# A change to a kernel

A Trainium2 kernel in Tile. Each change is traced through the code before it is run; then its result is given, and at the end why.

## The inputs

From the reference program:

~~~python
D_MODEL = 1024
BATCH = 1
SEQ = 512
DEPTH = 2
DEC_BATCH = 1
DEC_SEQ = 256
PAST_LEN = 128
N_MIXERS = 2
N_FOURIER_LAYERS = (DEPTH + 1) // 2
N_GDN_LAYERS = DEPTH // 2
FNET_GROUP_DIM = 128
FNET_GROUPS = D_MODEL // FNET_GROUP_DIM
GDN_HEAD_DIM = 128
GDN_HEADS = D_MODEL // GDN_HEAD_DIM
GDN_QK_DIM = GDN_HEADS * GDN_HEAD_DIM
GDN_V_DIM = GDN_HEADS * GDN_HEAD_DIM
GDN_QKV_DIM = 2 * GDN_QK_DIM + GDN_V_DIM
GDN_PROJ_DIM = GDN_QKV_DIM + GDN_V_DIM + 4 * GDN_HEADS
CONV_K = 5
CHUNK = 64
FFN_DIM = ((8 * D_MODEL + 3 * 256 - 1) // (3 * 256)) * 256
EPS = 1e-6
kernel_name = 'hybrid_fnet_gdn_adaln_encoder'
_drawn_inputs = setup_inputs
def setup_inputs(seed: int = 0) -> dict:
    key = jax.random.key(seed)
    ks = jax.random.split(key, 24)
    D = D_MODEL
    def nrm(k, shape, scale):
        return jax.random.normal(k, shape, jnp.float32) * scale
    dt = jnp.exp(jax.random.uniform(ks[13], (N_GDN_LAYERS, 2, GDN_HEADS), jnp.float32,
                                    minval=math.log(1e-3), maxval=math.log(1e-1)))
    return {
        'x_prompt': nrm(ks[0], (BATCH, SEQ, D), 1.0),
        'x_sample': nrm(ks[1], (DEC_BATCH, DEC_SEQ, D), 1.0),
        'c_prompt': nrm(ks[2], (BATCH, D), 1.0),
        'c_sample': nrm(ks[3], (DEC_BATCH, D), 1.0),
        'ada_w': nrm(ks[4], (DEPTH, D, 6 * D), 0.5 * D ** -0.5),
        'ada_b': nrm(ks[5], (DEPTH, 6 * D), 0.02),
        'norm_mix_g': 1.0 + nrm(ks[6], (DEPTH, D), 0.02),
        'norm_ffn_g': 1.0 + nrm(ks[7], (DEPTH, D), 0.02),
        'fnet_w': nrm(ks[8], (N_FOURIER_LAYERS, D, D), D ** -0.5),
        'fnet_b': nrm(ks[9], (N_FOURIER_LAYERS, D), 0.02),
        'gdn_w_in': nrm(ks[10], (N_GDN_LAYERS, D, GDN_PROJ_DIM), D ** -0.5),
        'gdn_conv_w': nrm(ks[11], (N_GDN_LAYERS, CONV_K, GDN_QKV_DIM), CONV_K ** -0.5),
        'gdn_a_log': jnp.log(jax.random.uniform(ks[12], (N_GDN_LAYERS, 2, GDN_HEADS), jnp.float32,
                                                minval=1.0, maxval=16.0)),
        'gdn_dt_bias': dt + jnp.log(-jnp.expm1(-dt)),
        'gdn_norm_g': 1.0 + nrm(ks[14], (N_GDN_LAYERS, GDN_HEAD_DIM), 0.02),
        'gdn_w_out': nrm(ks[15], (N_GDN_LAYERS, GDN_V_DIM, D), GDN_V_DIM ** -0.5),
        'ffn_w_gu': nrm(ks[16], (DEPTH, D, 2 * FFN_DIM), D ** -0.5),
        'ffn_w_down': nrm(ks[17], (DEPTH, FFN_DIM, D), FFN_DIM ** -0.5),
        'final_ada_w': nrm(ks[18], (D, 2 * D), 0.5 * D ** -0.5),
        'final_ada_b': nrm(ks[19], (2 * D,), 0.02),
        'final_norm_g': 1.0 + nrm(ks[20], (D,), 0.02),
    }
def setup_inputs(seed=0):
    import zlib
    import numpy as np
    out = dict(_drawn_inputs(seed))
    spreads = {}
    factors = {'norm_mix_g': 7.861,
     'norm_ffn_g': 7.021,
     'fnet_b': 8.0,
     'gdn_norm_g': 25.971,
     'final_norm_g': 9.345,
     'final_ada_b': 2.966}
    for name, (base, spread) in spreads.items():
        noise = np.random.default_rng([zlib.crc32(name.encode()), seed]).standard_normal(out[name].shape)
        drawn = base * np.exp(spread * noise) if base else spread * noise
        out[name] = __import__('jax').numpy.asarray(drawn.astype(out[name].dtype))
    for name, factor in factors.items():
        out[name] = (out[name] * factor).astype(out[name].dtype)
    return out
~~~

## The kernel

This version passes the check below. Parts that the changes do not touch are left out, as marked.

~~~python
import math
from contextlib import ExitStack
import numpy as np
import concourse.bass as bass
import concourse.tile as tile
from concourse import mybir
from concourse._compat import with_exitstack
F32 = mybir.dt.float32
F32R = mybir.dt.float32r
AF = mybir.ActivationFunctionType
ALU = mybir.AluOpType
AX = mybir.AxisListType
PSUM = bass.MemoryType.PSUM
DRAM = bass.MemoryType.DRAM
P = 128
D = 1024
KC = D // P
S0, S1 = 512, 256
T = S0 + S1
NT = T // P
SEGS = ((0, S0), (S0, S1))
FFN = 2816
HC = FFN // P
H = 8
EPS = 1e-6
PARTS = ((0, 8), (8, 7), (15, 7))
NEV0, NEV1 = S0 // 4 + 1, S1 // 4 + 1
BASE = 16
LEVELS = (16, 32, 64)
UN = (P + 1) * P
LANES = NT * P // BASE
LSTEP = BASE * (P + 1)
NEGBIG = -1e30
HOP = 1200.0
LEAD = 6000.0
_TAB = {}
def _tables():
    cols = {}
    parts = []
    def add(name, a):
        cols[name] = (sum(p.shape[1] for p in parts), a.shape[1])
        parts.append(a.astype(np.float32))
    i = np.arange(P)
    ph = 2 * np.pi * ((i[:, None] * i[None, :]) % P) / P
    add("cosd", np.cos(ph))
    add("sind", np.sin(ph))
    for g, s in ((0, S0), (1, S1)):
        sc = 1.0 / math.sqrt(s * P)
        for kt in range(s // 2 // P):
            t = kt * P + i
            for par in (0, 1):
                cs = np.arange(par, s // 2 + 1, 2)
                ss = np.arange(par if par else 2, s // 2, 2)
                a = 2 * np.pi * ((t[:, None] * cs[None, :]) % s) / s
                b = 2 * np.pi * ((t[:, None] * ss[None, :]) % s) / s
                add(f"seq{g}_{kt}_{par}", np.concatenate([np.cos(a) * sc, np.sin(b) * sc], 1))
    fcols = sum(p.shape[1] for p in parts)
    tri = np.triu(np.ones((P, P)))
    add("tri", tri)
    add("trl", tri.T)
    for b in LEVELS:
        add(f"L{b}", (((i[:, None] // (2 * b)) == (i[None, :] // (2 * b))) & ((i[:, None] // b) != (i[None, :] // b))))
    for b in LEVELS:
        even = ((i // b) % 2 == 0)[:, None]
        add(f"A{b}", np.where(even, tri, tri.T))
        add(f"B{b}", np.where(even, tri.T, tri))
    e16 = np.zeros((P, BASE * BASE))
    e16[:] = np.eye(BASE).reshape(1, -1)
    add("eye16", e16)
    tab = np.concatenate(parts, 1)
    _TAB.update(cols=cols, fcols=fcols, tab=np.ascontiguousarray(tab), n=tab.shape[1])
_tables()
COLS = _TAB["cols"]
FCOLS = _TAB["fcols"]
GCOLS = _TAB["n"] - FCOLS
DBG = {}
@with_exitstack
# ... lines 78 to 81 left out
):
    nc = tc.nc
    V, A_, G = nc.vector, nc.scalar, nc.gpsimd
    const = ctx.enter_context(tc.tile_pool(name="const", reuse_waits="tile", bufs=1))
    wpool = ctx.enter_context(tc.tile_pool(name="wpool", reuse_waits="tile", bufs=2))
    hpool = ctx.enter_context(tc.tile_pool(name="hpool", reuse_waits="tile", bufs=1))
    dram = ctx.enter_context(tc.tile_pool(name="dram", reuse_waits="tile", bufs=1, space=DRAM))
    def dbg(name, tiles):
        if name in DBG:
            for c, t in enumerate(tiles):
                nc.sync.dma_start(DBG[name][c], t)
    ident = const.tile([P, P], F32, name="ident")
    nc.sync.dma_start(ident, ident_d)
    ones = const.tile([P, P], F32, name="ones")
    V.memset(ones, 1.0)
    eps = const.tile([P, 1], F32, name="eps")
    V.memset(eps, EPS)
    lnq = const.tile([P, 1], F32, name="lnq")
    V.memset(lnq, -0.5 * math.log(P))
    def mm(out, lhsT, rhs, start=True, stop=True, **kw):
        nc.tensor.matmul(out, lhsT, rhs, start=start, stop=stop, **kw)
    def ln_exp_tables(after):
        with tc.issue_after(after.ins):
            return nc.scalar.preload_act_table_set("natural_log_exp_and_others")
    def load_block(w2d, k0, kc, m0):
        stg = wpool.tile([P, KC, P], F32, name="stg", bufs=2)
        nc.sync.dma_start(stg[:, :kc, :], w2d[k0 * P : (k0 + kc) * P, m0 : m0 + P].rearrange("(k p) n -> p k n", p=P))
        wh = wpool.tile([P, KC, P], F32R, name="wh")
        with tc.high_priority():
            A_.copy(wh[:, :kc, :], stg[:, :kc, :])
        wl = wpool.tile([P, KC, P], F32R, name="wl")
        with tc.high_priority():
            V.tensor_tensor(wl[:, :kc, :], stg[:, :kc, :], wh[:, :kc, :].bitcast(F32), ALU.subtract)
        return wh, wl
    def product(pool, w, ah, al, kc, tick=None):
        wh, wl = w
        out = []
        for g, (lo, ln) in enumerate(SEGS):
            ps = pool.tile([P, ln], F32, name=f"pr{g}", bufs=2 - g if pool.name == "ppr1" else None)
            for k in range(kc):
                for n, (a, b) in enumerate(((wh, ah), (wh, al), (wl, ah))):
                    mm(ps, a[:, k, :], b[k][:, lo : lo + ln], start=(k == 0 and n == 0), stop=(k == kc - 1 and n == 2))
                if tick:
                    tick(ln * 3 * 0.425)
            out.append(ps)
        return out
    def split_to(ah, al, src, eng=None):
        A_.copy(ah, src)
        (eng or V).tensor_tensor(al, src, ah.bitcast(F32), ALU.subtract)
    hh = [hpool.tile([P, T], F32R, name=f"hh{c}") for c in range(KC)]
    hl = [hpool.tile([P, T], F32R, name=f"hl{c}") for c in range(KC)]
    modT = const.tile([P, 14, KC, 2], F32, name="modT")
    biasT = const.tile([P, 14 * KC], F32, name="biasT")
    gT = const.tile([P, 50], F32, name="gT")
    cwT = const.tile([P, 120], F32, name="cwT")
    csT = const.tile([P, KC, 32], F32, name="csT")
    amod = const.tile([P, 5, KC, 2], F32, name="amod")
    def setup(ps_sm, wk):
        c16 = wk.tile([16, P], F32, name="c16")
# ... lines 141 to 143 left out
        rows = wk.tile([P, P], F32, name="rows")
        nc.sync.dma_start(rows[0:96, :], ada_b.rearrange("l (s p) -> (l s) p", p=P))
        nc.sync.dma_start(rows[96:112, :], final_ada_b.rearrange("(s p) -> s p", p=P))
        rows2 = wk.tile([P, P], F32, name="rows2")
# ... lines 148 to 152 left out
        rows3 = wk.tile([P, P], F32, name="rows3")
        nc.sync.dma_start(rows3[0:120, :], gdn_conv_w.rearrange("l d (s p) -> (l d s) p", p=P))
        V.memset(csT, 0.0)
        pt = ps_sm.tile([P, 512], F32, name="sm")
# ... lines 157 to 164 left out
    def ada(s, ps_sm, apool):
        w2d, c0 = (ada_w[s // 6], (s % 6) * D) if s < 12 else (final_ada_w, (s - 12) * D)
        ps = ps_sm.tile([P, 512], F32, name="sm")
        for k in range(KC):
            at = apool.tile([P, D], F32, name="at", bufs=3)
# ... lines 170 to 173 left out
        av = apool.tile([P, 256], F32, name="av", bufs=1)
        V.tensor_copy(av, ps[:, 0:256])
        pt = ps_sm.tile([P, 512], F32, name="sm")
# ... lines 177 to 184 left out
    SH, SC = (0, 3, 6, 9, 12), (1, 4, 7, 10, 13)
    GATE = (2, 5, 8, 11)
    GOFF = (0, 16, 8, 24, 32)
    def make_amod(n):
        V.scalar_tensor_tensor(amod[:, n], modT[:, SC[n]], 1.0,
                               gT[:, GOFF[n] : GOFF[n] + KC].unsqueeze(2).to_broadcast([P, KC, 2]), ALU.add, ALU.mult)
    def rms_scale(xs, psp, wk, load):
        acc = None
        for c in range(KC):
            sq = wk.tile([P, T], F32, name="sq", bufs=3)
# ... lines 195 to 199 left out
        rs = wk.tile([P, T], F32, name="rs", bufs=1)
        if load:
            ins = ln_exp_tables(ins)
        for g, (lo, ln) in enumerate(SEGS):
            ps = psp.tile([P, ln], F32, name=f"pr{g}")
# ... lines 205 to 209 left out
    def modulated(n, c, x, rs, wk):
        t = wk.tile([P, T], F32, name="nt", bufs=2)
        for g, (lo, ln) in enumerate(SEGS):
            V.scalar_tensor_tensor(t[:, lo : lo + ln], x[:, lo : lo + ln], amod[:, n, c, g : g + 1], rs[:, lo : lo + ln],
                                   ALU.mult, ALU.mult)
        return t
    def norm_h(n, xs, psp, wk, load=True):
        make_amod(n)
        rs = rms_scale(xs, psp, wk, load)
        for c in range(KC):
            t = modulated(n, c, xs[c], rs, wk)
            for g, (lo, ln) in enumerate(SEGS):
                sh = modT[:, SH[n], c, g : g + 1]
                A_.activation(hh[c][:, lo : lo + ln], t[:, lo : lo + ln], AF.Identity, bias=sh)
                V.scalar_tensor_tensor(hl[c][:, lo : lo + ln], t[:, lo : lo + ln], sh, hh[c][:, lo : lo + ln].bitcast(F32),
                                       ALU.add, ALU.subtract)
    def residual(x, ps, gate, m):
        for g, (lo, ln) in enumerate(SEGS):
            V.scalar_tensor_tensor(x[:, lo : lo + ln], ps[g], modT[:, gate, m, g : g + 1], x[:, lo : lo + ln],
                                   ALU.mult, ALU.add)
    def ffn(l, xs, psp, wk, between):
        wgu, wdn = ffn_w_gu[l], ffn_w_down[l]
        for c0, cn in PARTS:
            gh, gl = [], []
            for i in range(cn):
                m = c0 + i
                pg = product(psp, load_block(wgu, 0, KC, m * P), hh, hl, KC)
                sg = wk.tile([P, T], F32, name="sg", bufs=2)
# ... lines 238 to 242 left out
                ah = wk.tile([P, T], F32R, name=f"gh{i}", bufs=1)
                al = wk.tile([P, T], F32R, name=f"gl{i}", bufs=1)
# ... lines 245 to 252 left out
    xd = dram.tile([KC, P, T], F32, name="xd")
    with ExitStack() as l0:
        xpool = l0.enter_context(tc.tile_pool(name="xpool0", reuse_waits="tile", bufs=1))
        xs = [xpool.tile([P, T], F32, name=f"x{c}") for c in range(KC)]
        apool = l0.enter_context(tc.tile_pool(name="apool", reuse_waits="tile", bufs=1))
        psm = l0.enter_context(tc.tile_pool(name="psm0", reuse_waits="tile", bufs=2, space=PSUM))
        with ExitStack() as fs:
            pbig = fs.enter_context(tc.tile_pool(name="pbig0", reuse_waits="tile", bufs=3, space=PSUM))
            fp = fs.enter_context(tc.tile_pool(name="fp", reuse_waits="tile", bufs=1))
            wk = fs.enter_context(tc.tile_pool(name="fwk", reuse_waits="tile", bufs=2))
            xt = fp.tile([P, NT, D], F32, name="xt")
# ... lines 264 to 266 left out
            ftab = fp.tile([P, FCOLS], F32, name="ftab")
            nc.sync.dma_start(ftab, tab_d[:, :FCOLS])
            setup(psm, wk)
            ss = fp.tile([P, NT], F32, name="ss")
            for j in range(NT):
                junk = wk.tile([P, D], F32, name="junk", bufs=1)
# ... lines 273 to 276 left out
            xe = [fp.tile([P, D], F32, name=f"xe{i}") for i in range(3)]
            xo = [fp.tile([P, D], F32, name=f"xo{i}") for i in range(3)]
            for i, (a, b) in enumerate(pairs):
                xb = wk.tile([P, D], F32, name="junk", bufs=1)
# ... lines 281 to 287 left out
            for c in range(KC):
                pt = pbig.tile([P, 1024], F32, name="big")
# ... lines 290 to 292 left out
                ps = pbig.tile([P, 1024], F32, name="big")
# ... lines 294 to 301 left out
                pc = wk.tile([P, NC0 + NC1], F32, name="pc")
                sn = wk.tile([P, S0 // 2 + S1 // 2 - 2], F32, name="sn")
# ... lines 304 to 315 left out
                pf = pbig.tile([P, 1024], F32, name="big")
# ... lines 317 to 320 left out
                ts_ = wk.tile([P, NC0 + NC1 - 4], F32, name="ts_")
                A_.copy(ts_, pf[:, 512 : 512 + NC0 + NC1 - 4])
                mx = wk.tile([P, T], F32, name="mx")
# ... lines 324 to 329 left out
        with ExitStack() as fs:
            fp = fs.enter_context(tc.tile_pool(name="fp2", reuse_waits="tile", bufs=1))
            ppr = fs.enter_context(tc.tile_pool(name="ppr0", reuse_waits="tile", bufs=2, space=PSUM))
            ada(2, psm, apool)
            gb = fp.tile([P, KC, 2], F32, name="gb")
# ... lines 335 to 343 left out
        with ExitStack() as fs:
            wk = fs.enter_context(tc.tile_pool(name="wk0", reuse_waits="tile", bufs=1))
            ppr = fs.enter_context(tc.tile_pool(name="ppr0b", reuse_waits="tile", bufs=2, space=PSUM))
# ... lines 347 to 349 left out
            def between():
                cnt[0] += 1
                if todo and cnt[0] % 4 == 1:
                    ada(todo.pop(0), psm, apool)
# ... lines 354 to 360 left out
    ogd = dram.tile([H, P, T], F32, name="ogd")
    xe = dram.tile([KC, P, T], F32, name="xe")
    gcd = dram.tile([NT * 16, P], F32, name="gcd")
    with ExitStack() as gs:
        ga = gs.enter_context(tc.tile_pool(name="ga", reuse_waits="tile", bufs=1))
        gp = gs.enter_context(tc.tile_pool(name="gp", reuse_waits="tile", bufs=1))
        dgp = gs.enter_context(tc.tile_pool(name="dgp", reuse_waits="tile", bufs=2, space=DRAM))
        psm = gs.enter_context(tc.tile_pool(name="psm1", reuse_waits="tile", bufs=3, space=PSUM))
        pax = gs.enter_context(tc.tile_pool(name="pax1", reuse_waits="tile", bufs=2, space=PSUM))
        ppr = gs.enter_context(tc.tile_pool(name="ppr1", reuse_waits="tile", bufs=1, space=PSUM))
        win = gdn_w_in[0]
        gtab = gp.tile([P, GCOLS], F32, name="gtab")
        nc.sync.dma_start(gtab, tab_d[:, FCOLS:])
        def mask(name, n=1):
            o, w = COLS[name]
            o -= FCOLS
            m = gtab[:, o : o + w]
            return m if n == 1 else m.unsqueeze(1).to_broadcast([P, n, w])
        def work(name="wa", bufs=2):
            return ga.tile([P, T + 2], F32, name=name, bufs=bufs)
        al = gp.tile([P, 16], F32, name="al")
        nc.sync.dma_start(al, gdn_a_log[0].rearrange("a h -> (a h)").partition_broadcast(P))
        dtb = gp.tile([P, 16], F32, name="dtb")
# ... lines 384 to 388 left out
        for g, (lo, ln) in enumerate(SEGS):
            A_.copy(abT[:, lo : lo + ln], pab[g])
        abk = gp.tile([P, NT, 32], F32, name="uu")
        for j in range(NT):
            pt = psm.tile([P, 512], F32, name="sm")
# ... lines 394 to 396 left out
        lg = gp.tile([P, NT, 32], F32, name="rl")
        A_.activation(lg, abk, AF.Abs)
        A_.activation(lg, lg, AF.Exp, scale=-1.0)
        A_.activation(lg, lg, AF.Ln, bias=1.0)
        gg = gp.tile([P, NT, 16], F32, name="tmp")
        V.scalar_tensor_tensor(gg, abk[:, :, 0:16], 0.0, lg[:, :, 0:16], ALU.max, ALU.add)
        V.scalar_tensor_tensor(gg, gg, -1.0, al.unsqueeze(1).to_broadcast([P, NT, 16]), ALU.mult, ALU.mult)
        ngml = gp.tile([P, NT, 16], F32, name="ngml")
        V.scalar_tensor_tensor(ngml, abk[:, :, 16:32], 0.0, lg[:, :, 16:32], ALU.min, ALU.subtract)
        gc = gp.tile([P, NT, 16], F32, name="gc")
        pt = psm.tile([P, 512], F32, name="sm")
# ... lines 408 to 411 left out
        V.tensor_copy(gc[:, :, 8:16], pt[:, 48:96].rearrange("p (t h) -> p t h", h=8))
        V.tensor_tensor(ngml, ngml, gc, ALU.subtract)
        tot = gp.tile([P, NT, 16], F32, name="tot")
        V.tensor_copy(tot, pt[:, 96:192].rearrange("p (t h) -> p t h", h=16))
        kds = gp.tile([P, NT, 16], F32, name="kds")
        V.tensor_tensor(kds, tot, ngml, ALU.add)
        A_.activation(kds, kds, AF.Exp)
        A_.activation(tot, tot, AF.Exp)
        neg = gp.tile([P, NT, 16], F32, name="neg")
        A_.activation(neg, gc, AF.Exp)
        V.tensor_scalar(neg, neg, -1.0, None, ALU.mult)
        pt = psm.tile([P, 512], F32, name="sm")
        nc.tensor.transpose(pt[:96, :P], gc.rearrange("p t h -> p (t h)"), ident)
        gcr = gp.tile([96, P], F32, name="xx", bufs=4)
        V.tensor_copy(gcr, pt[:96, :P])
        nc.sync.dma_start(gcd, gcr)
        gcd_v = gcd.rearrange("(t d h) i -> h d t i", d=2, h=8)
        def dram_full(t):
            return bass.AP(t.tensor, t.offset, [[P, P], [UN, NT], [1, P]])
        def dram_lanes(t):
            return bass.AP(t.tensor, t.offset, [[LSTEP, LANES], [P, BASE], [1, BASE]])
        solved = [dgp.tile([NT * UN], F32, name=f"solved{i}", bufs=1) for i in range(2)]
        zero = work()
        V.memset(zero[:, :T], 0.0)
        for i in range(2):
            nc.sync.dma_start(dram_full(solved[i]), zero[:, :T].rearrange("p (t i) -> p t i", i=P))
        o16 = COLS["eye16"][0] - FCOLS
        eye16 = gtab[:LANES, o16 : o16 + BASE * BASE]
        def silu_factor(e, src, eng):
            eng.tensor_scalar(e, src, -44.0, None, ALU.max)
            A_.activation(e, e, AF.Exp, scale=-1.0)
            A_.activation(e, e, AF.Ln, bias=1.0)
            A_.activation(e, e, AF.Exp, scale=-1.0)
        other = {"gen": None, "credit": 0.0, "need": 0.0}
        def tick(ns):
            other["credit"] += ns
            while other["gen"] is not None and other["credit"] >= other["need"]:
                other["credit"] -= other["need"]
                advance()
        def advance():
            try:
                other["need"] = next(other["gen"])
            except StopIteration:
                other["gen"] = None
        def start(gen):
            drain()
            other.update(gen=gen, credit=0.0, need=0.0)
        def drain():
            while other["gen"] is not None:
                advance()
        pad = ga.tile([P, T + 6], F32, name="pad")
# ... lines 463 to 465 left out
        def conv_block(h, which, pool, tag, bufs):
            wb = load_block(win, 0, KC, which * D + h * P)
            pq = product(ppr, wb, hh, hl, KC, tick)
            with tc.high_priority():
                A_.copy(pad[:, 2 : 2 + S0], pq[0])
                A_.copy(pad[:, S0 + 4 : T + 4], pq[1])
            acc = work()
            for d in range(5):
                wc = cwT[:, d * 24 + which * 8 + h : d * 24 + which * 8 + h + 1]
                if d == 0:
                    V.tensor_scalar(acc, pad[:, d : d + T + 2], wc, None, ALU.mult)
                else:
                    V.scalar_tensor_tensor(acc, pad[:, d : d + T + 2], wc, acc, ALU.mult, ALU.add)
            e = work("we")
            silu_factor(e, acc, G)
            out = pool.tile([P, T], F32, name=tag, bufs=bufs)
            V.tensor_tensor(out[:, :S0], acc[:, :S0], e[:, :S0], ALU.mult)
            V.tensor_tensor(out[:, S0:], acc[:, S0 + 2 :], e[:, S0 + 2 :], ALU.mult)
            return out
        def feat_norm(src, scale, bias, pool, sq, rs):
            A_.activation(sq, src, AF.Square)
            for lo, ln in SEGS:
                ps = pool.tile([P, 512], F32, name="ax" if pool is pax else "sm")
                mm(ps[:, :ln], ones, sq[:, lo : lo + ln])
                if pool is pax:
                    tick(ln * 1.67)
                A_.activation(rs[:, lo : lo + ln], ps[:, :ln], AF.Ln, bias=eps, scale=scale)
            A_.activation(rs, rs, AF.Exp, scale=-0.5, bias=bias)
            return rs
        def tiles6(ap):
            return ap.rearrange("p (t i) -> p t i", i=P)
        NB = 3
        def pairwise(lhs, rhs, done, transpose=False):
            for b0 in range(0, NT, NB):
                pt = pax.tile([P, 512], F32, name="ax")
                for i in range(NB):
                    sl = slice((b0 + i) * P, (b0 + i + 1) * P)
                    o = pt[:, i * P : (i + 1) * P]
                    if transpose:
                        nc.tensor.transpose(o, lhs[:, sl], ident)
                    else:
                        mm(o, lhs[:, sl], rhs[:, sl])
                done(b0, tiles6(pt[:, : NB * P]))
                tick(NB * 215.0)
        def token_major(src, name):
            out = gp.tile([P, NT, P], F32, name=name, bufs=2)
            pairwise(src, None, lambda b0, ps: A_.copy(out[:, b0 : b0 + NB], ps), transpose=True)
            return out
        def both(ap, n=NT):
            return ap.unsqueeze(1).to_broadcast([P, 2, n, P])
        def prepare(h):
            def col(t, d, j):
                return t[:, j, d * 8 + h : d * 8 + h + 1]
            pm = gp.tile([P, 2, NT, P], F32, name="pm", bufs=2)
            for d in range(2):
                nc.sync.dma_start(pm[:, d], gcd_v[h, d].partition_broadcast(P))
            kT = conv_block(h, 1, gp, "kT", 2)
            qd = gp.tile([P, 2, NT, P], F32, name="qd", bufs=2)
            A_.activation(qd, pm, AF.Exp)
            for d in range(2):
                G.affine_select(pm[:, d], pm[:, d], pattern=[[0, NT], [1 - 2 * d, P]], compare_op=ALU.is_ge, fill=NEGBIG,
                                base=0, channel_multiplier=2 * d - 1)
                for j in range(NT):
                    A_.activation(pm[:, d, j], pm[:, d, j], AF.Exp, bias=col(ngml, d, j))
            at = gp.tile([P, NT, P], F32, name="at", bufs=2)
            V.tensor_tensor(at, pm[:, 0], pm[:, 1], ALU.add)
            qT = conv_block(h, 0, ga, "qT", 1)
            rs = feat_norm(kT, 1.0, 0.0, pax, work()[:, :T], work("we")[:, :T])
            V.tensor_tensor(kT, kT, rs, ALU.mult)
            vT = conv_block(h, 2, ga, "vT", 1)
            pairwise(kT, kT, lambda b0, ps: V.tensor_tensor(at[:, b0 : b0 + NB], ps, at[:, b0 : b0 + NB], ALU.mult))
            atd = dgp.tile([NT * UN], F32, name="atd")
            nc.sync.dma_start(dram_full(atd), at)
            cc = solve(h, atd)
            rs = feat_norm(qT, 1.0, lnq, pax, work()[:, :T], work("we")[:, :T])
            V.tensor_tensor(qT, qT, rs, ALU.mult)
            V.tensor_tensor(qd, qd, both(tiles6(qT)), ALU.mult)
            kk = token_major(kT, "kk")
            wb = load_block(win, 0, KC, 3 * D + h * P)
            pz = product(ppr, wb, hh, hl, KC, tick)
            e = work("we")[:, :T]
            zs = gp.tile([P, T], F32, name="zs", bufs=2)
            with tc.high_priority():
                for g, (lo, ln) in enumerate(SEGS):
                    A_.copy(zs[:, lo : lo + ln], pz[g])
            silu_factor(e, zs, G)
            V.tensor_tensor(zs, e, zs, ALU.mult)
            vk = token_major(vT, "vk")
            pairwise(kT, qT, lambda b0, ps: V.tensor_tensor(pm[:, :, b0 : b0 + NB], both(ps, NB), pm[:, :, b0 : b0 + NB], ALU.mult))
            return pm, qd, at, cc, kT, kk, vk, zs
        def solve(h, atd):
            uu = gp.tile([LANES, 2, BASE * BASE], F32, name="uu")
            nc.sync.dma_start(uu[:, 0].rearrange("p (a b) -> p a b", b=BASE), dram_lanes(atd))
            V.tensor_copy(uu[:, 1], uu[:, 0][:, ::-1])
            u4 = uu.rearrange("p d (a b) -> p d a b", b=BASE)
            rl = gp.tile([LANES, 2, BASE * BASE], F32, name="rl")
            V.tensor_copy(rl, eye16.unsqueeze(1).to_broadcast([LANES, 2, BASE * BASE]))
            r4 = rl.rearrange("p d (a b) -> p d a b", b=BASE)
            tmp = gp.tile([LANES, BASE * BASE // 2], F32, name="tmp")
            for k in range(BASE - 1):
                n = BASE - 1 - k
                sh = [LANES, 2, k + 1, n]
                t = tmp[:, : 2 * (k + 1) * n].rearrange("p (d a b) -> p d a b", d=2, a=k + 1)
                V.tensor_tensor(t, r4[:, :, : k + 1, k : k + 1].to_broadcast(sh), u4[:, :, k : k + 1, k + 1 :].to_broadcast(sh), ALU.mult)
                V.tensor_tensor(r4[:, :, : k + 1, k + 1 :], r4[:, :, : k + 1, k + 1 :], t, ALU.subtract)
            V.tensor_tensor(uu[:, 0], rl[:, 0], rl[:, 1][:, ::-1], ALU.add)
            V.tensor_tensor(uu[:, 0], uu[:, 0], eye16, ALU.subtract)
            nc.sync.dma_start(dram_lanes(solved[h % 2]), uu[:, 0].rearrange("p (a b) -> p a b", b=BASE))
            cc = gp.tile([P, NT, P], F32, name="cc", bufs=2)
            nc.sync.dma_start(cc, dram_full(solved[h % 2]))
            return cc
        def invert(h, at, cc):
            rr = gp.tile([P, 2, NT, P], F32, name="rr")
            halves = range(0, NT, NB)
            yield LEAD
            for lv in LEVELS:
                r1, r2, ps = {}, {}, {}
                for b0 in halves:
                    cm = cc[:, b0 : b0 + NB]
                    r1[b0] = gp.tile([P, NB, P], F32, name="r1", bufs=2)
                    r2[b0] = gp.tile([P, NB, P], F32, name="r2", bufs=2)
                    V.tensor_tensor(r1[b0], cm, mask(f"A{lv}", NB), ALU.mult)
                    G.tensor_tensor(r2[b0], cm, mask(f"B{lv}", NB), ALU.mult)
                yield HOP
                t1 = {}
                for b0 in halves:
                    pt = psm.tile([P, 512], F32, name="sm")
                    for i in range(NB):
                        nc.tensor.transpose(pt[:, i * P : (i + 1) * P], r1[b0][:, i], ident)
                    t1[b0] = gp.tile([P, NB, P], F32, name="t1", bufs=2)
                    A_.copy(t1[b0], tiles6(pt[:, : NB * P]))
                yield HOP
                zz = {}
                for b0 in halves:
                    pt = psm.tile([P, 512], F32, name="sm")
                    for i in range(NB):
                        mm(pt[:, i * P : (i + 1) * P], at[:, b0 + i], t1[b0][:, i])
                    zz[b0] = gp.tile([P, NB, P], F32, name="r1", bufs=2)
                    V.tensor_tensor(zz[b0], tiles6(pt[:, : NB * P]), mask(f"L{lv}", NB), ALU.mult)
                yield HOP
                for b0 in halves:
                    cm = cc[:, b0 : b0 + NB]
                    pt = psm.tile([P, 512], F32, name="sm")
                    for i in range(NB):
                        mm(pt[:, i * P : (i + 1) * P], zz[b0][:, i], r2[b0][:, i])
                    V.tensor_tensor(cm, cm, tiles6(pt[:, : NB * P]), ALU.subtract)
            for b0 in halves:
                for d in range(2):
                    G.affine_select(rr[:, d, b0 : b0 + NB], cc[:, b0 : b0 + NB], pattern=[[0, NB], [1 - 2 * d, P]],
                                    compare_op=ALU.is_ge, fill=0.0, base=0, channel_multiplier=2 * d - 1)
            return rr
        def scan(h, pm, qd, at, cc, kT, kk, vk, zs):
            def col(t, d, j):
                return t[:, j, d * 8 + h : d * 8 + h + 1]
            rr = yield from invert(h, at, cc)
            st = gp.tile([P, 2, NT, P], F32, name="st")
            yy = gp.tile([P, 2, NT, P], F32, name="yy")
            orders = ((0, (0, 1, 2, 3)), (1, (3, 2, 1, 0)), (0, (4, 5)), (1, (5, 4)))
            for stp in range(4):
                live = [(d, od, od[stp]) for d, od in orders if stp < len(od)]
                xx, yk = {}, {}
                if stp:
                    yield HOP
                for d, od, j in live:
                    if stp == 0:
                        xx[d, j] = vk[:, j]
                    else:
                        pk = psm.tile([P, 512], F32, name="sm")
                        mm(pk[:, :P], kT[:, j * P : (j + 1) * P], st[:, d, j])
                        xx[d, j] = gp.tile([P, P], F32, name="xx", bufs=4)
                        V.scalar_tensor_tensor(xx[d, j], pk[:, :P], col(neg, d, j), vk[:, j], ALU.mult, ALU.add)
                yield HOP
                for d, od, j in live:
                    py = psm.tile([P, 512], F32, name="sm")
                    mm(py[:, :P], rr[:, d, j], xx[d, j])
                    if stp + 1 < len(od):
                        yk[d, j] = gp.tile([P, P], F32, name="yk", bufs=4)
                        A_.activation(yk[d, j], py[:, :P], AF.Copy, scale=col(kds, d, j))
                    A_.copy(yy[:, d, j], py[:, :P])
                if yk:
                    yield HOP
                for d, od, j in live:
                    if stp + 1 == len(od):
                        continue
                    jn = od[stp + 1]
                    pu = psm.tile([P, 512], F32, name="sm")
                    mm(pu[:, :P], kk[:, j], yk[d, j])
                    if stp == 0:
                        A_.copy(st[:, d, jn], pu[:, :P])
                    else:
                        V.scalar_tensor_tensor(st[:, d, jn], st[:, d, j], col(tot, d, j), pu[:, :P], ALU.mult, ALU.add)
            yield HOP
            firsts = {(d, od[0]) for d, od in orders}
            ob = gp.tile([P, T], F32, name="ob")
            for b0 in range(0, NT, NB):
                po = psm.tile([P, 512], F32, name="sm")
                for j in range(b0, b0 + NB):
                    ops = []
                    for d in range(2):
                        if (d, j) not in firsts:
                            ops.append((st[:, d, j], qd[:, d, j]))
                        ops.append((yy[:, d, j], pm[:, d, j]))
                    for i, (a, b) in enumerate(ops):
                        mm(po[:, (j - b0) * P : (j - b0 + 1) * P], a, b, start=(i == 0), stop=(i == len(ops) - 1))
                A_.copy(ob[:, b0 * P : (b0 + NB) * P], po[:, : NB * P])
            flat = "p t i -> p (t i)"
            sq = gp.tile([P, NT, P], F32, name="sqo").rearrange(flat)
            yield 2 * HOP
            rs = feat_norm(ob, 1.0 / P, 0.0, psm, sq, gp.tile([P, 2, NT, P], F32, name="rr")[:, 0].rearrange(flat))
            V.scalar_tensor_tensor(ob, ob, gT[:, 48:49], rs, ALU.mult, ALU.mult)
            V.tensor_tensor(zs, ob, zs, ALU.mult)
            nc.sync.dma_start(ogd[h], zs)
        with tc.manual_schedule(engines={mybir.EngineType.PE}):
            ready = prepare(0)
            for h in range(1, H):
                start(scan(h - 1, *ready))
                ready = prepare(h)
            start(scan(H - 1, *ready))
            for h in range(H - 1):
                ob = work()[:, :T]
                nc.sync.dma_start(ob, ogd[h])
                split_to(hh[h], hl[h], ob)
            for m in range(KC):
                po = product(ppr, load_block(gdn_w_out[0], 0, H - 1, m * P), hh, hl, H - 1, tick)
                xm = work("we")[:, :T]
                nc.sync.dma_start(xm, xd[m])
                residual(xm, po, GATE[2], m)
                nc.sync.dma_start(xe[m], xm)
            drain()
    with ExitStack() as l1:
        xpool = l1.enter_context(tc.tile_pool(name="xpool1", reuse_waits="tile", bufs=1))
        xs = [xpool.tile([P, T], F32, name=f"x{c}") for c in range(KC)]
        ppr = l1.enter_context(tc.tile_pool(name="ppr2", reuse_waits="tile", bufs=2, space=PSUM))
        pbig = l1.enter_context(tc.tile_pool(name="pbig2", reuse_waits="tile", bufs=2, space=PSUM))
        for c in range(KC):
            nc.sync.dma_start(xs[c], xe[c])
        wk = l1.enter_context(tc.tile_pool(name="wk1", reuse_waits="tile", bufs=1))
        ob = wk.tile([P, T], F32, name="ol")
# ... lines 704 to 709 left out
        norm_h(3, xs, ppr, wk, False)
        ffn(1, xs, ppr, wk, lambda: None)
        dbg("x4", xs)
        make_amod(4)
        rs = rms_scale(xs, ppr, wk, True)
        for c in range(KC):
            t = modulated(4, c, xs[c], rs, wk)
            for g, (lo, ln) in enumerate(SEGS):
                A_.activation(t[:, lo : lo + ln], t[:, lo : lo + ln], AF.Identity, bias=modT[:, SH[4], c, g : g + 1])
            pt = pbig.tile([P, 1024], F32, name="big")
            for j in range(NT):
                nc.tensor.transpose(pt[:, j * P : (j + 1) * P], t[:, j * P : (j + 1) * P], ident)
            yt = wk.tile([P, NT, P], F32, name="yt", bufs=2)
# ... lines 723 to 726 left out
_INS = ['x_prompt', 'x_sample', 'c_prompt', 'c_sample', 'ada_w', 'ada_b', 'norm_mix_g', 'norm_ffn_g', 'fnet_w', 'fnet_b',
        'gdn_w_in', 'gdn_conv_w', 'gdn_a_log', 'gdn_dt_bias', 'gdn_norm_g', 'gdn_w_out', 'ffn_w_gu', 'ffn_w_down',
        'final_ada_w', 'final_ada_b', 'final_norm_g']
_OUTS = [((1, S0, D), 'float32'), ((1, S1, D), 'float32')]
def kernel(**inputs):
# ... lines 732 to 737 left out
    for name, a in host:
        arrays[f"in_{name}_dram"] = a
        args.append(nc.dram_tensor(f"in_{name}_dram", a.shape, mybir.dt.from_np(a.dtype), kind="ExternalInput").ap())
    for i, (shape, dtype) in enumerate(_OUTS):
        args.append(nc.dram_tensor(f"out_{i}_dram", shape, mybir.dt.from_np(np.dtype(dtype)), kind="ExternalOutput").ap())
# ... lines 743 to 747 left out
~~~

## The check

Each version is built for the chip and then run in the instruction-level simulator with its race detector on. The run must end, and the outputs must be finite and agree with the reference within bounds. A version can fail by a data race, a semaphore race, a deadlock, NaN or inf, wrong values, a read of memory that it has not written, or a refusal by the build. The simulator fills memory that was never written with NaN and refuses most reads of bytes that still belong to an earlier tile. Tile gives a tile its slot at its first write; tiles of one tag take their slots in the order in which the code first writes them, while other ready work may be reordered; a deadlock over slots is found when the kernel is built.

## Change 1, to the kernel above

~~~diff
--- before.py
+++ after.py
@@ -1,3 +1,4 @@
+import heapq
 import math
 from contextlib import ExitStack
 import numpy as np
@@ -31,8 +32,9 @@
 LANES = NT * P // BASE
 LSTEP = BASE * (P + 1)
 NEGBIG = -1e30
-HOP = 1200.0
-LEAD = 6000.0
+HOP = 1150.0
+PLACES = (16500.0, 19000.0, 24500.0, 27500.0, 33000.0)
+SCAN = 35000.0
 _TAB = {}
 def _tables():
     cols = {}
@@ -59,7 +61,8 @@
     add("tri", tri)
     add("trl", tri.T)
     for b in LEVELS:
-        add(f"L{b}", (((i[:, None] // (2 * b)) == (i[None, :] // (2 * b))) & ((i[:, None] // b) != (i[None, :] // b))))
+        add(f"L{b}", 1.0 * (((i[:, None] // (2 * b)) == (i[None, :] // (2 * b))) & ((i[:, None] // b) != (i[None, :] // b)))
+            * (-1.0 if b == LEVELS[-1] else 1.0))
     for b in LEVELS:
         even = ((i // b) % 2 == 0)[:, None]
         add(f"A{b}", np.where(even, tri, tri.T))
@@ -74,6 +77,7 @@
 FCOLS = _TAB["fcols"]
 GCOLS = _TAB["n"] - FCOLS
 DBG = {}
+TCARGS = dict(schedule_with_timeline_sim=True)
 @with_exitstack
 def encoder_kernel(
     ctx, tc, x_prompt, x_sample, c_prompt, c_sample, ada_w, ada_b, norm_mix_g, norm_ffn_g, fnet_w, fnet_b,
@@ -122,7 +126,7 @@
                 for n, (a, b) in enumerate(((wh, ah), (wh, al), (wl, ah))):
                     mm(ps, a[:, k, :], b[k][:, lo : lo + ln], start=(k == 0 and n == 0), stop=(k == kc - 1 and n == 2))
                 if tick:
-                    tick(ln * 3 * 0.425)
+                    tick(ln * 3 * 0.421)
             out.append(ps)
         return out
     def split_to(ah, al, src, eng=None):
@@ -442,23 +446,29 @@
             A_.activation(e, e, AF.Exp, scale=-1.0)
             A_.activation(e, e, AF.Ln, bias=1.0)
             A_.activation(e, e, AF.Exp, scale=-1.0)
-        other = {"gen": None, "credit": 0.0, "need": 0.0}
+        line = {"now": 0.0, "n": 0, "due": []}
+        scanned = set()
+        def at_time(t, fn):
+            line["n"] += 1
+            heapq.heappush(line["due"], (t, line["n"], fn))
+        def run_next():
+            t, _, fn = heapq.heappop(line["due"])
+            fn()
         def tick(ns):
-            other["credit"] += ns
-            while other["gen"] is not None and other["credit"] >= other["need"]:
-                other["credit"] -= other["need"]
-                advance()
-        def advance():
-            try:
-                other["need"] = next(other["gen"])
-            except StopIteration:
-                other["gen"] = None
-        def start(gen):
-            drain()
-            other.update(gen=gen, credit=0.0, need=0.0)
+            line["now"] += ns
+            while line["due"] and line["due"][0][0] <= line["now"]:
+                run_next()
         def drain():
-            while other["gen"] is not None:
-                advance()
+            while line["due"]:
+                line["now"] = max(line["now"], line["due"][0][0])
+                run_next()
+        def run(gen):
+            def step():
+                with tc.high_priority():
+                    wait = next(gen, None)
+                if wait is not None:
+                    at_time(line["now"] + wait, step)
+            return step
         pad = ga.tile([P, T + 6], F32, name="pad")
         V.memset(pad[:, 0:2], 0.0)
         V.memset(pad[:, S0 + 2 : S0 + 4], 0.0)
@@ -487,8 +497,6 @@
             for lo, ln in SEGS:
                 ps = pool.tile([P, 512], F32, name="ax" if pool is pax else "sm")
                 mm(ps[:, :ln], ones, sq[:, lo : lo + ln])
-                if pool is pax:
-                    tick(ln * 1.67)
                 A_.activation(rs[:, lo : lo + ln], ps[:, :ln], AF.Ln, bias=eps, scale=scale)
             A_.activation(rs, rs, AF.Exp, scale=-0.5, bias=bias)
             return rs
@@ -506,7 +514,6 @@
                     else:
                         mm(o, lhs[:, sl], rhs[:, sl])
                 done(b0, tiles6(pt[:, : NB * P]))
-                tick(NB * 215.0)
         def token_major(src, name):
             out = gp.tile([P, NT, P], F32, name=name, bufs=2)
             pairwise(src, None, lambda b0, ps: A_.copy(out[:, b0 : b0 + NB], ps), transpose=True)
@@ -519,6 +526,7 @@
             pm = gp.tile([P, 2, NT, P], F32, name="pm", bufs=2)
             for d in range(2):
                 nc.sync.dma_start(pm[:, d], gcd_v[h, d].partition_broadcast(P))
+            base = line["now"]
             kT = conv_block(h, 1, gp, "kT", 2)
             qd = gp.tile([P, 2, NT, P], F32, name="qd", bufs=2)
             A_.activation(qd, pm, AF.Exp)
@@ -529,18 +537,29 @@
                     A_.activation(pm[:, d, j], pm[:, d, j], AF.Exp, bias=col(ngml, d, j))
             at = gp.tile([P, NT, P], F32, name="at", bufs=2)
             V.tensor_tensor(at, pm[:, 0], pm[:, 1], ALU.add)
+            out = {"pm": pm, "qd": qd, "at": at, "kT": kT}
+            def norm_k():
+                rs = feat_norm(kT, 1.0, 0.0, pax, work()[:, :T], work("we")[:, :T])
+                V.tensor_tensor(kT, kT, rs, ALU.mult)
+            def chunk_kk():
+                pairwise(kT, kT, lambda b0, ps: V.tensor_tensor(at[:, b0 : b0 + NB], ps, at[:, b0 : b0 + NB], ALU.mult))
+                atd = dgp.tile([NT * UN], F32, name="atd")
+                nc.sync.dma_start(dram_full(atd), at)
+                out["cc"] = solve(h, atd)
+                out["kk"] = token_major(kT, "kk")
+            def norm_q():
+                rs = feat_norm(qT, 1.0, lnq, pax, work()[:, :T], work("we")[:, :T])
+                V.tensor_tensor(qT, qT, rs, ALU.mult)
+                V.tensor_tensor(qd, qd, both(tiles6(qT)), ALU.mult)
+            def chunk_kq():
+                pairwise(kT, qT, lambda b0, ps: V.tensor_tensor(pm[:, :, b0 : b0 + NB], both(ps, NB), pm[:, :, b0 : b0 + NB], ALU.mult))
+            def values():
+                out["vk"] = token_major(vT, "vk")
+            for t, fn in zip(PLACES, (norm_k, chunk_kk, norm_q, chunk_kq, values)):
+                at_time(base + t, fn)
+            at_time(base + SCAN, run(scan(h, out)))
             qT = conv_block(h, 0, ga, "qT", 1)
-            rs = feat_norm(kT, 1.0, 0.0, pax, work()[:, :T], work("we")[:, :T])
-            V.tensor_tensor(kT, kT, rs, ALU.mult)
             vT = conv_block(h, 2, ga, "vT", 1)
-            pairwise(kT, kT, lambda b0, ps: V.tensor_tensor(at[:, b0 : b0 + NB], ps, at[:, b0 : b0 + NB], ALU.mult))
-            atd = dgp.tile([NT * UN], F32, name="atd")
-            nc.sync.dma_start(dram_full(atd), at)
-            cc = solve(h, atd)
-            rs = feat_norm(qT, 1.0, lnq, pax, work()[:, :T], work("we")[:, :T])
-            V.tensor_tensor(qT, qT, rs, ALU.mult)
-            V.tensor_tensor(qd, qd, both(tiles6(qT)), ALU.mult)
-            kk = token_major(kT, "kk")
             wb = load_block(win, 0, KC, 3 * D + h * P)
             pz = product(ppr, wb, hh, hl, KC, tick)
             e = work("we")[:, :T]
@@ -550,10 +569,9 @@
                     A_.copy(zs[:, lo : lo + ln], pz[g])
             silu_factor(e, zs, G)
             V.tensor_tensor(zs, e, zs, ALU.mult)
-            vk = token_major(vT, "vk")
-            pairwise(kT, qT, lambda b0, ps: V.tensor_tensor(pm[:, :, b0 : b0 + NB], both(ps, NB), pm[:, :, b0 : b0 + NB], ALU.mult))
-            return pm, qd, at, cc, kT, kk, vk, zs
+            out["zs"] = zs
         def solve(h, atd):
+            se = G
             uu = gp.tile([LANES, 2, BASE * BASE], F32, name="uu")
             nc.sync.dma_start(uu[:, 0].rearrange("p (a b) -> p a b", b=BASE), dram_lanes(atd))
             V.tensor_copy(uu[:, 1], uu[:, 0][:, ::-1])
@@ -566,8 +584,8 @@
                 n = BASE - 1 - k
                 sh = [LANES, 2, k + 1, n]
                 t = tmp[:, : 2 * (k + 1) * n].rearrange("p (d a b) -> p d a b", d=2, a=k + 1)
-                V.tensor_tensor(t, r4[:, :, : k + 1, k : k + 1].to_broadcast(sh), u4[:, :, k : k + 1, k + 1 :].to_broadcast(sh), ALU.mult)
-                V.tensor_tensor(r4[:, :, : k + 1, k + 1 :], r4[:, :, : k + 1, k + 1 :], t, ALU.subtract)
+                se.tensor_tensor(t, r4[:, :, : k + 1, k : k + 1].to_broadcast(sh), u4[:, :, k : k + 1, k + 1 :].to_broadcast(sh), ALU.mult)
+                se.tensor_tensor(r4[:, :, : k + 1, k + 1 :], r4[:, :, : k + 1, k + 1 :], t, ALU.subtract)
             V.tensor_tensor(uu[:, 0], rl[:, 0], rl[:, 1][:, ::-1], ALU.add)
             V.tensor_tensor(uu[:, 0], uu[:, 0], eye16, ALU.subtract)
             nc.sync.dma_start(dram_lanes(solved[h % 2]), uu[:, 0].rearrange("p (a b) -> p a b", b=BASE))
@@ -577,7 +595,6 @@
         def invert(h, at, cc):
             rr = gp.tile([P, 2, NT, P], F32, name="rr")
             halves = range(0, NT, NB)
-            yield LEAD
             for lv in LEVELS:
                 r1, r2, ps = {}, {}, {}
                 for b0 in halves:
@@ -586,7 +603,12 @@
                     r2[b0] = gp.tile([P, NB, P], F32, name="r2", bufs=2)
                     V.tensor_tensor(r1[b0], cm, mask(f"A{lv}", NB), ALU.mult)
                     G.tensor_tensor(r2[b0], cm, mask(f"B{lv}", NB), ALU.mult)
-                yield HOP
+                if lv != LEVELS[0]:
+                    yield HOP
+                if lv == LEVELS[-1]:
+                    for d in range(2):
+                        G.affine_select(rr[:, d], cc, pattern=[[0, NT], [1 - 2 * d, P]], compare_op=ALU.is_ge, fill=0.0,
+                                        base=0, channel_multiplier=2 * d - 1)
                 t1 = {}
                 for b0 in halves:
                     pt = psm.tile([P, 512], F32, name="sm")
@@ -608,16 +630,19 @@
                     pt = psm.tile([P, 512], F32, name="sm")
                     for i in range(NB):
                         mm(pt[:, i * P : (i + 1) * P], zz[b0][:, i], r2[b0][:, i])
-                    V.tensor_tensor(cm, cm, tiles6(pt[:, : NB * P]), ALU.subtract)
-            for b0 in halves:
-                for d in range(2):
-                    G.affine_select(rr[:, d, b0 : b0 + NB], cc[:, b0 : b0 + NB], pattern=[[0, NB], [1 - 2 * d, P]],
-                                    compare_op=ALU.is_ge, fill=0.0, base=0, channel_multiplier=2 * d - 1)
+                    if lv != LEVELS[-1]:
+                        V.tensor_tensor(cm, cm, tiles6(pt[:, : NB * P]), ALU.subtract)
+                    else:
+                        hp = P // 2
+                        A_.copy(rr[:hp, 0, b0 : b0 + NB, hp:], tiles6(pt[:hp, : NB * P])[:, :, hp:])
+                        A_.copy(rr[hp:, 1, b0 : b0 + NB, :hp], tiles6(pt[hp:, : NB * P])[:, :, :hp])
             return rr
-        def scan(h, pm, qd, at, cc, kT, kk, vk, zs):
+        def scan(h, src):
+            pm, qd, kT, kk = src["pm"], src["qd"], src["kT"], src["kk"]
             def col(t, d, j):
                 return t[:, j, d * 8 + h : d * 8 + h + 1]
-            rr = yield from invert(h, at, cc)
+            rr = yield from invert(h, src["at"], src["cc"])
+            vk, zs = src["vk"], src["zs"]
             st = gp.tile([P, 2, NT, P], F32, name="st")
             yy = gp.tile([P, 2, NT, P], F32, name="yy")
             orders = ((0, (0, 1, 2, 3)), (1, (3, 2, 1, 0)), (0, (4, 5)), (1, (5, 4)))
@@ -675,12 +700,12 @@
             V.scalar_tensor_tensor(ob, ob, gT[:, 48:49], rs, ALU.mult, ALU.mult)
             V.tensor_tensor(zs, ob, zs, ALU.mult)
             nc.sync.dma_start(ogd[h], zs)
+            scanned.add(h)
         with tc.manual_schedule(engines={mybir.EngineType.PE}):
-            ready = prepare(0)
-            for h in range(1, H):
-                start(scan(h - 1, *ready))
-                ready = prepare(h)
-            start(scan(H - 1, *ready))
+            for h in range(H):
+                prepare(h)
+            while H - 2 not in scanned:
+                run_next()
             for h in range(H - 1):
                 ob = work()[:, :T]
                 nc.sync.dma_start(ob, ogd[h])
~~~

### Trace

1. The diff, hunk by hunk.
- `heapq` is imported. `LEAD` goes, `HOP` becomes 1150, and `PLACES` and `SCAN` are added.
- Mask `L64` is negated and made float. `TCARGS` is a new dict.
- The tick rate inside `product` becomes 0.421.
- The single-generator pacing becomes a heap of timed functions, with `run` stepping a generator under `high_priority`.
- Ticks leave `feat_norm` and `pairwise`.
- `prepare` defers five functions and the scan through the dict `out`.
- The inner loop of `solve` moves to GpSimd (tiles `rl`, `tmp`, `uu`).
- `invert` drops two yields, fills `rr` at level 64 before the correction, and copies two PSUM quadrants into it.
- `scan` reads `src`. The driver loop calls `run_next` until head 6 is in `scanned`.

2. `L64` and the new `rr`. Before, the last level did `cm = cm - zz^T r2`. With the sign flipped, `pt` holds minus the old product, so `rr` needs old `cc` plus `pt`. The new code only copies `pt`. Is `cc` zero in the off-diagonal 64-blocks at that point? `solved` is zero-filled and `dram_lanes` writes only 16x16 diagonal blocks: 48 lanes at step 2064, and 8*2064 = 16512 = UN. Level 16 changes only cells inside 32-blocks, level 32 only cells inside 64-blocks, because a block-masked `zz` times a block-diagonal `r2` stays inside its block. The off-diagonal 64-blocks are therefore zero, and a copy equals the subtraction.

3. Does the skipped subtraction lose anything in the diagonal blocks? At level 64 `zz` lives only off-diagonal and `r2` is block-diagonal, so the product is zero there. `affine_select` takes upper cells for d=0 and lower for d=1 from the level-32 result, which is final for those blocks. The other halves, `rr[64:,0,:,:64]` and `rr[:64,1,:,64:]`, are filled with 0.0. `rr[:hp, 0, ..., hp:]` is the upper block and `rr[hp:, 1, ..., :hp]` the lower. Shapes are [64, 3, 64] on both sides, and ScalarE may read PSUM. The values agree.

4. Order on `rr` and `cc`. The `affine_select` calls on `G` follow level 32's `V.tensor_tensor(cm, ...)` in the code and precede the `A_.copy` calls; both touch one tile, so tracked RAW and WAW edges join them. `cc` is not written again. GpSimd touches SBUF only here, as the Trainium skill (GPSIMD Engine Reference) requires.

5. `solve` on `G`. Operands are `tmp`, `rl` and `uu`, all SBUF, 48 partitions, with three free dims. At k=0, n=15 and `t` has 30 columns; at k=7, n=8 and `t` has 2*8*8 = 128 columns, exactly the size of `tmp`; at k=14, n=1 and `t` has 30. Every step stays within its own partitions, and the V-to-G and G-to-V edges on `rl` are tile dependencies. Element by element the arithmetic is the same fp32 multiply and subtract. No fault.

6. The time line. One product ticks 8*(646.7+323.3) = 7760, so `prepare` advances 31040. Relative to its base, kT's product ends at 7760, qT's at 15520, vT's at 23280 and z's at 31040.
- `norm_k` at 16500: kT exists.
- `chunk_kk` at 19000: `at` exists, and it sets `cc` and `kk`.
- `norm_q` at 24500: is `qT` bound? It was assigned after 15520, yes.
- `chunk_kq` at 27500: kT and qT are both normalised.
- `values` at 33000 falls in the next `prepare`; `vT` is that call's own closure variable, set at 23280.
- The scan at 35000 finds `at` and `cc`, and later `vk` and `zs` (set at 31040).
The generator body runs only at its first `next`, so `src["cc"]` is not looked up too early. Heap ties fall to the unique `n`, and none of these functions ticks, so there is no re-entry.

7. Length of a scan. `invert` yields 2+3+3 = 8; the steps yield 2+3+3+2 = 10; then one HOP and one double. `at_time(line["now"] + wait)` rounds to whole ticks: 1150 takes 2*646.7 or 4*323.3 = 1293, and the double about 2587. The total is 19*1293+2587 = 27160, ending near 62200 to 62900. The next scan starts at 31040+35000 = 66040. Two scans do not overlap, so single-slot `rr`, `st`, `yy`, `ob` and `sqo` are never claimed while a later-coded reader of the old tile remains.

8. Slot reuse by tag, times relative to head h.
- `pm` (2): head h+2 writes at 62080; the last read, in the `po` block, is after 19 hops, about 59600 to 60250.
- `qd` and `kT` (2): rewritten from about 69800, last read before 60300.
- `qT` (1): rewritten at 46560, last read at 27500.
- `vT` (1): rewritten at 54320, last read at 33000.
- `kk`, `vk`, `cc`, `at`, `zs` (2): the third tile comes at least 62080 after the first, later than every reader.
- `wa`/`we`: in `conv_block`, `acc` is made after the product whose ticks may run `norm_k`, so no such tile stays open across one.
- `r1`: the two `r1` tiles are transposed before `zz` takes the tag.
- `xx` and `yk` (4): at most four live.
Could PE program order close a cycle with slot waits? Each reused slot's accessors all precede the new first write in the code, and first writes within a tag keep code order, so all edges point backwards.

9. Priority. `high_priority` around `next(gen)` raises only ready work. PE stays in code order under `manual_schedule`. Scan and deferred work use different PSUM tags, `sm` against `ax`.

10. PSUM inside an open group. Deferred matmuls fall between accumulating matmuls of `pr0` or `pr1`. By the Trainium skill (PSUM) a starting matmul clears bits only in its own 2 KiB bank and quadrants; `sm` 3 + `ax` 2 + `pr0` 2 + `pr1` 1 is eight separate banks. The open sum is kept.

11. The end of the loop. After head 7, now = 248316. Scan 6 began at 186237+35000 = 221237 and has at most a step or so left. `run_next` does not advance `now`, so it requeues at no more than 248316+2300 = 250616, below scan 7's 252276. `values` for head 7 (250276) may run first, harmlessly. Head 6 is then added and the loop ends with a non-empty heap. The reads of `ogd[0..6]` follow their writes.

12. Scan 7 runs in the ticks of the output products (8*6790 = 54300), then `drain` empties the heap. It reads none of `hh` or `hl`, which `split_to` overwrites after all `prepare` products are coded. `xm` and `ob` are made outside any tick. `ogd[7]` is written before the last section.

13. Left-out lines: `TCARGS` is used in no printed line, and parts of `kernel` are hidden; nothing is concluded from them. No tile grew, so space is unchanged.

14. Weighing. No certain or possible fault was found. The riskiest new access is the quadrant copy into `rr` in place of a subtraction from `cc`; it is closed by the zero-filled `solved` together with the negated `L64`. Next is the tight slot timing, closed by the gap between 62900 and 66040. The forecast is a pass, with the residual risk in the builder's treatment of the new order.

Verdict before the run: it passes the check (chance of passing: 86 in 100).

### Result

The version passed the check.

## Why change 1 passed

A near version produced NaN or inf:

~~~text
NonfiniteError: ogd_5953 has 98304 nan elements, 100%
~~~

From that version to this one:

~~~diff
--- before.py
+++ after.py
@@ -78,4 +78,5 @@
 GCOLS = _TAB["n"] - FCOLS
 DBG = {}
+TCARGS = dict(schedule_with_timeline_sim=True)
 @with_exitstack
 def encoder_kernel(
@@ -447,4 +448,5 @@
             A_.activation(e, e, AF.Exp, scale=-1.0)
         line = {"now": 0.0, "n": 0, "due": []}
+        scanned = set()
         def at_time(t, fn):
             line["n"] += 1
@@ -699,7 +701,10 @@
             V.tensor_tensor(zs, ob, zs, ALU.mult)
             nc.sync.dma_start(ogd[h], zs)
+            scanned.add(h)
         with tc.manual_schedule(engines={mybir.EngineType.PE}):
             for h in range(H):
                 prepare(h)
+            while H - 2 not in scanned:
+                run_next()
             for h in range(H - 1):
                 ob = work()[:, :T]
~~~

It could most easily have broken in the hand-over from the scans to the output projection. Scans now run from a timed heap, while `for h in range(H - 1):` reads `ogd[0]` to `ogd[6]`.

One tick is 256\*3\*0.421 = 323.3, or twice that for 512 columns. A `prepare` therefore advances 96 units of 323.3, about 31040. Scan 6 is due 35000 after its base, so it starts 14 units into `prepare(7)`. Its 19 `HOP` waits round to 4 units each and its `2 * HOP` to 8, which would put the last step at unit 98. `prepare(7)` ends at 96, so the last step, which holds `nc.sync.dma_start(ogd[h], zs)`, is still in the heap.

The line that keeps it right is `while H - 2 not in scanned:` with `run_next()`; `scanned.add(h)` follows the store. By the printed times a single pop suffices: scan 6 is due near 248676, before head 7's `values` near 250276.

The near version lacks that loop. Its read of `ogd[6]` is coded before the write. The message reports 98304 NaN elements, which is 128\*768, one head, 100% of it. The deciding rule comes from the stated check: memory never written holds NaN. That the slice is head 6 follows from the code; the message does not name the head.

The trace in hindsight. Step 11 decided it: it found scan 6 unfinished after head 7 and the reads of `ogd[0..6]` placed after their writes. It is loose in two places. "Scan 6 began at 186237+35000 = 221237" gives the due time; the first tick at or past it is near 221803. "`values` for head 7 (250276) may run first" is false: scan 6's last step is due near 248676, so it pops first. Neither changes the verdict.

The counts of steps 5, 6, 7 and 10 recompute. Step 12 writes "8*6790 = 54300"; the product is 54320, which still leaves room for scan 7. Step 9 leaned on the builder's treatment of priority, and step 13 named left-out lines without resting on them. The pass settles the doubt in step 14 about the new order, for the build and the simulator only; a chip run is not run.

To carry over. When deferred work runs from a paced queue, compute what is still queued where a later loop reads its results, and check that a completion test, not the pacing, forces the last needed write to be coded before that read.
